# A change to a kernel

A Trainium2 kernel in Tile. Each change is traced through the code before it is run; then its result is given, and at the end why.

## The inputs

From the reference program:

~~~python
D_MODEL = 1024
BATCH = 1
SEQ = 256
DEPTH = 2
N_MIXERS = 3
DEEPNORM_ALPHA = (2.0 * DEPTH) ** 0.25
DEEPNORM_BETA = (8.0 * DEPTH) ** -0.25
LN_EPS = 1e-5
NEG_INF = -1e30
CONV_KERNEL = 31
SHORT_KERNEL = 3
NSA_HEADS = 16
NSA_KV_HEADS = 4
NSA_GROUP = NSA_HEADS // NSA_KV_HEADS
HEAD_DIM = D_MODEL // NSA_HEADS
CMP_BLOCK = 32
CMP_STRIDE = 16
SLC_BLOCK = 64
SLC_TOP_N = 16
SLC_FORCED_LOCAL = 2
FORCE_BONUS = 1e4
WINDOW = 512
PHI_HIDDEN = 2 * HEAD_DIM
NSA_QBLK = 64
NSA_IN_COLS = NSA_HEADS * HEAD_DIM + 6 * NSA_KV_HEADS * HEAD_DIM + 3 * NSA_HEADS
D_FF = 2816
N_EXPERTS = 8
TOP_K = 2
D_FF_EXPERT = 3584
kernel_name = "hybrid_conformer_shortconv_nsa_moe_deepnorm"
_drawn_inputs = setup_inputs
def setup_inputs(seed: int = 0) -> dict:
    key = jax.random.key(seed)
    ks = iter(jax.random.split(key, 40))
    f32 = jnp.float32
    D, dh = D_MODEL, HEAD_DIM
    nA, nB, nC = _count(N_MIXERS, 0), _count(N_MIXERS, 1), _count(N_MIXERS, 2)
    nDense, nMoE = _count(2, 0), _count(2, 1)
    def nrm(shape, scale):
        return jax.random.normal(next(ks), shape, f32) * scale
    def gain(shape):
        return 1.0 + nrm(shape, 0.02)
    beta = DEEPNORM_BETA
    return {
        "x": nrm((BATCH, SEQ, D), 1.0),
        "ln_mix_g": gain((DEPTH, D)),
        "ln_mix_b": nrm((DEPTH, D), 0.02),
        "ln_ffn_g": gain((DEPTH, D)),
        "ln_ffn_b": nrm((DEPTH, D), 0.02),
        "conf_w_in": nrm((nA, D, 2 * D), D ** -0.5),
        "conf_w_dw": nrm((nA, CONV_KERNEL, D), CONV_KERNEL ** -0.5),
        "conf_b_dw": nrm((nA, D), 0.02),
        "conf_ln_g": gain((nA, D)),
        "conf_ln_b": nrm((nA, D), 0.02),
        "conf_w_out": nrm((nA, D, D), beta * D ** -0.5),
        "sc_w_in": nrm((nB, D, 3 * D), D ** -0.5),
        "sc_w_conv": nrm((nB, SHORT_KERNEL, D), SHORT_KERNEL ** -0.5),
        "sc_w_out": nrm((nB, D, D), beta * D ** -0.5),
        "nsa_w_in": nrm((nC, D, NSA_IN_COLS), D ** -0.5),
        "nsa_pe_k": nrm((nC, CMP_BLOCK, dh), 0.1),
        "nsa_pe_v": nrm((nC, CMP_BLOCK, dh), 0.1),
        "nsa_wk1": nrm((nC, CMP_BLOCK * dh, PHI_HIDDEN), (CMP_BLOCK * dh) ** -0.5),
        "nsa_wk2": nrm((nC, PHI_HIDDEN, dh), PHI_HIDDEN ** -0.5),
        "nsa_wv1": nrm((nC, CMP_BLOCK * dh, PHI_HIDDEN), (CMP_BLOCK * dh) ** -0.5),
        "nsa_wv2": nrm((nC, PHI_HIDDEN, dh), PHI_HIDDEN ** -0.5),
        "nsa_w_out": nrm((nC, D, D), beta * D ** -0.5),
        "ffn_w_gate": nrm((nDense, D, D_FF), D ** -0.5),
        "ffn_w_up": nrm((nDense, D, D_FF), D ** -0.5),
        "ffn_w_down": nrm((nDense, D_FF, D), beta * D_FF ** -0.5),
        "moe_w_router": nrm((nMoE, D, N_EXPERTS), D ** -0.5),
        "moe_w_gate": nrm((nMoE, N_EXPERTS, D, D_FF_EXPERT), D ** -0.5),
        "moe_w_up": nrm((nMoE, N_EXPERTS, D, D_FF_EXPERT), D ** -0.5),
        "moe_w_down": nrm((nMoE, N_EXPERTS, D_FF_EXPERT, D), beta * D_FF_EXPERT ** -0.5),
    }
def setup_inputs(seed=0):
    import zlib
    import numpy as np
    out = dict(_drawn_inputs(seed))
    spreads = {}
    factors = {'conf_b_dw': 4.2, 'conf_ln_g': 8.0, 'conf_ln_b': 6.562}
    for name, (base, spread) in spreads.items():
        noise = np.random.default_rng([zlib.crc32(name.encode()), seed]).standard_normal(out[name].shape)
        drawn = base * np.exp(spread * noise) if base else spread * noise
        out[name] = __import__('jax').numpy.asarray(drawn.astype(out[name].dtype))
    for name, factor in factors.items():
        out[name] = (out[name] * factor).astype(out[name].dtype)
    return out
~~~

## The kernel

This version passes the check below.

~~~python
import numpy as np
from contextlib import ExitStack
import concourse.bass as bass
import concourse.bacc as bacc
import concourse.tile as tile
from concourse import bass_utils, mybir
from concourse.bass import ds
from concourse.masks import make_identity
F32 = mybir.dt.float32
F32R = mybir.dt.float32r
I32 = mybir.dt.int32
AF = mybir.ActivationFunctionType
ALU = mybir.AluOpType
AX = mybir.AxisListType
PSUM = bass.MemoryType.PSUM
P = 128
D = 1024
KD = D // P
T = 256
NB = T // P
DEPTH = 2
ALPHA = (2.0 * DEPTH) ** 0.25
EPS = 1e-5
CK = 31
SK = 3
DFF = 2816
NF = DFF // P
NE = 8
DFE = 3584
NCH = DFE // 512
CAP = 128
FAR = 1.0e6
BIG = 3.0e38
NVEC = CK + 3 + SK
RAW = 5
RAW2 = 3
HL = 8
N_PE = [7, 7, 7, 7, 7, 7, 7, 9]
N_POOL = [3, 3, 3, 3, 3, 3, 3, 0]
PE_TAPS = [list(range(2, 2 + n)) for n in N_PE]
POOL_TAPS = [list(range(CK - n, CK)) for n in N_POOL]
DG = 16
HELD = 3
HOOK = 3
EARLY = (0, 2, 4)
RW = [18, 2, 11, 3]
ZW = [12, 2]
PRE0 = 4
N_WARM = [9, 3, 3]
class Stream:
    def __init__(self, nc, hlp, fill, total):
        self.nc, self.hlp, self.fill, self.total = nc, hlp, fill, total
        self.raw, self.hl = {}, {}
        self.nload = self.nprep = self.nfree = 0
        self.sub, self.look, self.groups = nc.vector, HL, 2
    def load(self, src, n=1):
        for _ in range(n):
            if self.nload < self.total:
                t = src()
                if len(t) == 1 and self.nload not in (0, self.total - 1):
                    self.fill(self.nload, t[0], slice(0, 2048))
                    t = [t[0][:, c * 1024:(c + 1) * 1024] for c in range(2)]
                else:
                    if len(t) == 1:
                        t = [t[0][:, c * 1024:(c + 1) * 1024] for c in range(2)]
                    for c in range(2):
                        self.fill(self.nload, t[c], slice(c * 1024, (c + 1) * 1024))
                self.raw[self.nload] = (t, src)
                self.nload += 1
    def once(self):
        self.raw[self.nload - 1] = (self.raw[self.nload - 1][0], None)
    def done(self, n=1):
        self.nfree += n
        self.prep(self.nfree + self.look)
    def prep(self, upto, parts=1):
        nc = self.nc
        while self.nprep < min(upto, 2 * self.total):
            i, c = divmod(self.nprep, 2)
            n = 512 if i == self.total - 1 else 1024 // parts
            g = self.nprep % self.groups
            h = self.hlp.tile([P, 1024], F32R, tag="wh%d" % g, name="wh")
            l = self.hlp.tile([P, 1024], F32R, tag="wl%d" % g, name="wl")
            t, src = self.raw[i]
            for s in [slice(m * n, (m + 1) * n) for m in range(1024 // n)]:
                nc.scalar.copy(h[:, s], t[c][:, s])
                self.sub.tensor_sub(l[:, s], t[c][:, s], h[:, s].bitcast(F32))
            self.hl[self.nprep] = (h, l)
            self.hl.pop(self.nprep - HL, None)
            if c == 1:
                del self.raw[i]
                if src:
                    self.load(src)
            self.nprep += 1
    def w(self, i, c0, n):
        h, l = self.hl[2 * i + c0 // 1024]
        s = slice(c0 % 1024, c0 % 1024 + n)
        return h[:, s], l[:, s]
def build(nc, tc, a, out):
    with ExitStack() as ctx:
        pool = lambda n, b=1, **k: ctx.enter_context(tc.tile_pool(name=n, bufs=b, **k))
        rawp, hlp = pool("raw", RAW), pool("hl", HL // 2)
        cp, sp, xp, keep = pool("const"), pool("small", 4), pool("x", 2), pool("keep")
        ps = {}
        def banks(c, **n):
            for k, v in n.items():
                ps[k] = c.enter_context(tc.tile_pool(name="ps" + k, bufs=v, space=PSUM))
        ctx.enter_context(tc.manual_schedule())
        def bankA():
            return ps["A"].tile([P, 512], F32, tag="A", name="A")
        def bankB():
            return ps["B"].tile([P, 512], F32, tag="B", name="B")
        def bankT():
            return ps["T"].tile([P, 512], F32, tag="T", name="T")
        n_ci, n_co, n_sc, n_lead, n_last = 8, 4, 12, 3, 3
        ffn_order = []
        for f in range(NF):
            ffn_order.append(("ffn_gu", f))
            if f % 2 == 1 and 3 <= f and (f - 3) // 2 < NF // 2 - n_last:
                ffn_order.append(("ffn_dn", (f - 3) // 2))
        ffn_order += [("ffn_dn", t) for t in range(NF // 2 - n_last, NF // 2)]
        moe_order = []
        for q in range(NE * NCH + 1):
            if q < NE * NCH:
                moe_order += [("mg", q, 0), ("mg", q, 1), ("mu", q, 0), ("mu", q, 1)]
            if q >= 1:
                moe_order += [("md", q - 1, 0), ("md", q - 1, 1)]
        order = ([("conf_in", f) for f in range(n_ci)] + [("conf_out", t) for t in range(n_co)]
                 + ffn_order + [("sc_in", t) for t in range(n_sc)] + [("sc_out", t) for t in range(n_co)]
                 + moe_order)
        def fill(i, t, s):
            o = order[i]
            if len(o) == 2:
                nc.sync.dma_start(t, a[o[0]][o[1]][:, s])
            else:
                nc.sync.dma_start(t, a[o[0]][o[1] // NCH, o[1] % NCH, o[2]][:, s])
        x = [xp.tile([P, D], F32, tag="x0", name="x") for b in range(NB)]
        ones = cp.tile([P, P], F32, name="ones")
        nc.vector.memset(ones, 1.0)
        mhalf = cp.tile([P, 1], F32, name="mhalf")
        nc.vector.memset(mhalf, -0.5)
        nc.scalar.activation(mhalf, mhalf, AF.Sigmoid)
        nc.vector.memset(mhalf, -0.5)
        for b in range(NB):
            nc.sync.dma_start(x[b], a["x"][b * P:(b + 1) * P, :])
        ring = lambda p: lambda: [p.tile([P, 2048], F32, tag="raw", name="raw")]
        spare = lambda: [hlp.tile([P, 1024], F32, tag=t, name="raw") for t in ("wh1", "wl1")]
        st = Stream(nc, hlp, fill, len(order))
        st.load(ring(rawp))
        vec = cp.tile([P, KD, NVEC], F32, name="vec")
        nc.sync.dma_start(vec, a["vec"])
        st.load(ring(rawp), RAW - 1)
        wr = cp.tile([P, KD, NE], F32, name="wr")
        ident = cp.tile([P, P], F32, name="ident")
        make_identity(nc, ident)
        rev = cp.tile([P, NE], F32, name="rev")
        nc.gpsimd.iota(rev, pattern=[[-1, NE]], base=NE, channel_multiplier=0,
                       allow_small_or_imprecise_dtypes=True)
        iota = cp.tile([P, CAP], F32, name="iota")
        nc.gpsimd.iota(iota, pattern=[[1, CAP]], base=0, channel_multiplier=0,
                       allow_small_or_imprecise_dtypes=True)
        tri = cp.tile([P, P], F32, name="tri")
        nc.gpsimd.iota(tri, pattern=[[1, P]], base=0, channel_multiplier=-1,
                       allow_small_or_imprecise_dtypes=True)
        nc.vector.tensor_scalar(tri, tri, 0.0, None, op0=ALU.is_gt)
        lnv = []
        def next_lnv(eng=nc.sync):
            i = len(lnv)
            g = cp.tile([P, D], F32, tag="lng", name="lng")
            bb = cp.tile([P, D], F32, tag="lnb", name="lnb")
            for t, j in ((g, 2 * i), (bb, 2 * i + 1)):
                eng.dma_start(t, a["lnv"][j:j + 1, :].partition_broadcast(P).rearrange("p a d -> p (a d)"))
            lnv.append((g, bb))
        def acc3(out, lhs, rhs, first, last):
            nc.tensor.matmul(out, lhs[0], rhs[0], start=first, stop=False)
            nc.tensor.matmul(out, lhs[0], rhs[1], start=False, stop=False)
            nc.tensor.matmul(out, lhs[1], rhs[0], start=False, stop=last)
        def table(func):
            nc.scalar.activation(mhalf, mhalf, func)
            nc.gpsimd.memset(mhalf, -0.5)
        def warm(bk, n):
            for _ in range(n):
                nc.tensor.matmul(bk[:, 0:P], ones, ones, start=True, stop=True)
        def split(dst_h, dst_l, src):
            nc.scalar.copy(dst_h, src)
            nc.vector.tensor_sub(dst_l, src, dst_h.bitcast(F32))
        def cut(xt, k, b=None):
            s = slice(0, T) if b is None else slice(b * P, (b + 1) * P)
            return xt[0][:, k, s], xt[1][:, k, s]
        halves = [slice(0, 512), slice(512, 1024)]
        def moments(s):
            mv = sp.tile([P, 2], F32, tag="mv", name="mv")
            nc.vector.bn_aggr(mv, s)
            ve = sp.tile([P, 1], F32, tag="ve", name="ve")
            nc.vector.tensor_scalar(ve, mv[:, 1:2], EPS, None, op0=ALU.add)
            rs = sp.tile([P, 1], F32, tag="rs", name="rs")
            nc.gpsimd.tensor_tensor(rs, ve, mhalf, op=ALU.pow)
            return mv[:, 0:1], rs
        def new_stats(n):
            return sp.tile([P, n, 6], F32, tag="bn%d" % n, name="bn")
        def layer_norm(r, s, dst, i):
            mu, rs = moments(s)
            g, bb = lnv[i]
            for h in halves:
                nc.vector.scalar_tensor_tensor(r[:, h], r[:, h], mu, g[:, h], op0=ALU.subtract, op1=ALU.mult)
                nc.vector.scalar_tensor_tensor(dst[:, h], r[:, h], rs, bb[:, h], op0=ALU.mult, op1=ALU.add)
        def ln_tiles():
            return xp.tile([P, D], F32, tag="r", name="r", bufs=1), new_stats(2)
        def ln_half(xb, bk, h, r, s):
            nc.vector.scalar_tensor_tensor(r[:, halves[h]], xb[:, halves[h]], ALPHA, bk[h],
                                           op0=ALU.mult, op1=ALU.add)
            nc.vector.bn_stats(s[:, h, :], r[:, halves[h]])
        def ln_finish(r, s, i):
            dst = xp.tile([P, D], F32, tag="x%d" % ((i + 1) % 2), name="x")
            layer_norm(r, s, dst, i)
            return dst
        def post_ln(xb, bk, i):
            r, s = ln_tiles()
            for h in range(2):
                ln_half(xb, bk, h, r, s)
            return ln_finish(r, s, i)
        def transpose_half(src, k0, bank=bankT):
            pt = bank()
            for j in range(4):
                nc.tensor.transpose(pt[:, j * P:(j + 1) * P], src[:, (k0 + j) * P:(k0 + j + 1) * P], ident)
            return pt.rearrange("p (k t) -> p k t", k=4)
        def transpose_split(src, b, xt, bank=bankT):
            for k0 in (0, 4):
                pt = transpose_half(src, k0, bank)
                s = (slice(None), slice(k0, k0 + 4), slice(b * P, (b + 1) * P))
                split(xt[0][s], xt[1][s], pt)
        def new_xt(p):
            return tuple(p.tile([P, KD, T], F32R, tag=t, name=t, bufs=1) for t in ("xth", "xtl"))
        def rows_mm(i, kk, lhs, bk, first, last):
            for h in range(2):
                acc3(bk[h], lhs, st.w(i, kk * D + h * 512, 512), first, last)
        def project(base, xt, xs, i, mid, early, last, part=None):
            eager = part is not None
            ys = [None, None]
            for b in range(NB):
                bk = [bankB(), bankB()] if eager and b == 1 else [bankA(), bankA()]
                r, s = ln_tiles()
                if eager or b == 0:
                    for k in range(KD):
                        rows_mm(base + k // 2, k % 2, cut(xt, k, b), bk, k == 0, k == KD - 1)
                        if eager:
                            part(b, k)
                        if b == 1:
                            if k == KD - 3:
                                mid(0, ys[0])
                            if k < KD - 2:
                                st.done()
                    for h in range(2):
                        ln_half(xs[b], bk, h, r, s)
                else:
                    for h in range(2):
                        for k in range(KD):
                            acc3(bk[h], cut(xt, k, b), st.w(base + k // 2, (k % 2) * D + h * 512, 512),
                                 k == 0, k == KD - 1)
                            if h == 1:
                                mid(0, ys[0], k)
                                if k in EARLY:
                                    st.prep(st.nprep + 1)
                        ln_half(xs[b], bk, h, r, s)
                ys[b] = ln_finish(r, s, i)
                if b == 0:
                    early(ys[0])
            last(lambda: mid(1, ys[1]))
            st.done(2 if eager else 2 * n_co)
            return ys
        def lead(base, n, pool, xt):
            tm = {}
            def block(b, bank, post=None, hook=lambda: None):
                for t in range(n):
                    bk = bank()[:, 0:2 * P]
                    for k in range(KD):
                        acc3(bk, cut(xt, k, b), st.w(base + t, k * 2 * P, 2 * P), k == 0, k == KD - 1)
                        if k == HOOK and t == n - 1:
                            hook()
                        if b == NB - 1 and k == KD // 2 - 1:
                            st.done()
                    tm[t, b] = pool.tile([P, 2 * P], F32, tag="tm", name="tm", bufs=2 * n)
                    nc.scalar.copy(tm[t, b], bk)
                    if b == NB - 1 and t >= 1:
                        post(t - 1)
                    if b == NB - 1:
                        st.done()
                if b == NB - 1:
                    post(n - 1)
            def place(t, i, dst):
                for b in range(NB):
                    nc.tensor.transpose(dst[:, b * P:(b + 1) * P], tm[t, b][:, i * P:(i + 1) * P], ident)
            return block, place
        def small(n, shape, dt=F32):
            return cp.tile(shape, dt, tag=n, name=n)
        def pair(n, shape):
            return [small(n + str(b), shape) for b in range(NB)]
        sel, gate, posm = (small(n, [P, NB, NE]) for n in ("sel", "gate", "posm"))
        ma, mb, o1, o2 = pair("ma", [P, 1]), pair("mb", [P, 1]), pair("o1", [P, NE]), pair("o2", [P, NE])
        e2 = small("e2", [P, NB])
        def scope(name, **nb):
            c = ExitStack()
            p = c.enter_context(tc.tile_pool(name=name, bufs=2))
            banks(c, **nb)
            return c, p
        dc, dp = scope("dense")
        base = 0
        ac, ap = scope("conv", A=2, B=4, T=2)
        xt = new_xt(keep)
        wb = bankA()
        for b in range(NB):
            warm(wb, N_WARM[b])
            transpose_split(x[b], b, xt, bankB)
        warm(wb, N_WARM[2])
        st.prep(2, 2)
        upad = ap.tile([P, KD, T + CK - 1], F32, name="upad", bufs=1)
        nc.gpsimd.memset(upad[:, :, 0:CK - 1], 0.0)
        ctok = [xp.tile([P, D], F32, tag="r", name="ctok", bufs=1), xp.tile([P, D], F32, tag="x1", name="ctok")]
        cst = [new_stats(KD) for b in range(NB)]
        def conv_diag(f):
            dgs = []
            for j in PE_TAPS[f]:
                dg = ap.tile([P, P], F32, tag="dg", name="dg", bufs=DG)
                nc.scalar.mul(dg, ident, vec[:, f, j:j + 1])
                dgs.append(dg)
            return dgs
        def conv_taps(f, dgs):
            pt = bankT()
            for n, (j, dg) in enumerate(zip(PE_TAPS[f], dgs)):
                for b in range(NB):
                    nc.tensor.matmul(pt[:, b * P:(b + 1) * P], upad[:, f, j + b * P:j + (b + 1) * P], dg,
                                     start=(n == 0 and b == 0), stop=False)
            return pt
        def conv_dve(f):
            pa = [bankB()[:, 0:T] for m in range(2)]
            acc = [ap.tile([P, T], F32, tag="acc%d" % m, name="acc") for m in range(2)]
            prods = [ap.tile([P, T], F32, tag="pr%d" % min(n, 1), name="pr", bufs=1 + min(n, 1))
                     for n in range(len(POOL_TAPS[f]))]
            nc.scalar.activation(pa[0], upad[:, f, 0:T], AF.Identity, scale=vec[:, f, 0:1],
                                 bias=vec[:, f, CK:CK + 1])
            nc.scalar.mul(pa[1], upad[:, f, 1:1 + T], vec[:, f, 1:2])
            js = [j for j in range(2, CK) if j not in PE_TAPS[f] + POOL_TAPS[f]]
            def run(lo, hi):
                for n in range(lo, hi):
                    j = js[n]
                    dst = acc[n % 2] if n >= len(js) - 2 else pa[n % 2]
                    nc.vector.scalar_tensor_tensor(dst, upad[:, f, j:j + T], vec[:, f, j:j + 1], pa[n % 2],
                                                   op0=ALU.mult, op1=ALU.add)
            cut = len(js) - HELD if f < n_ci - 1 else len(js)
            def extra():
                for n, j in enumerate(POOL_TAPS[f]):
                    nc.scalar.mul(prods[n], upad[:, f, j:j + T], vec[:, f, j:j + 1])
                    if n:
                        nc.gpsimd.tensor_add(prods[0], prods[0], prods[n])
            def finish():
                run(cut, len(js))
                m = (len(js) - 2) % 2
                for pr in prods[0:1]:
                    nc.gpsimd.tensor_add(acc[m], acc[m], pr)
            run(0, cut)
            return acc, finish, extra
        def conv_tail(f, pt, acc):
            for m in range(2):
                for b in range(NB):
                    nc.tensor.matmul(pt[:, b * P:(b + 1) * P], acc[m][:, b * P:(b + 1) * P], ident,
                                     start=False, stop=(m == 1 and b == NB - 1))
            for b in range(NB):
                nc.scalar.copy(ctok[b][:, f * P:(f + 1) * P], pt[:, b * P:(b + 1) * P])
        def conv_stats(f, *bl):
            for b in bl:
                nc.vector.bn_stats(cst[b][:, f, :], ctok[b][:, f * P:(f + 1) * P])
        accs, pts, dgs = {}, {}, {}
        held = lambda: None
        for f in range(n_ci + 2):
            if f < n_ci:
                dgs[f] = conv_diag(f)
                pm = bankA()
                for g in range(2):
                    o = pm[:, g * T:(g + 1) * T]
                    if f == 0:
                        for lo in range(0, KD, 4):
                            for k in range(lo, lo + 4):
                                (wh, wl), (xh, xl) = st.w(0, g * D + k * P, P), cut(xt, k)
                                nc.tensor.matmul(o, wh, xh, start=(k == 0), stop=False)
                                nc.tensor.matmul(o, wh, xl, start=False, stop=False)
                            for k in range(lo, lo + 4):
                                wl, xh = st.w(0, g * D + k * P, P)[1], cut(xt, k)[0]
                                nc.tensor.matmul(o, wl, xh, start=False, stop=(k == KD - 1))
                    else:
                        for k in range(KD):
                            acc3(o, st.w(base + f, g * D + k * P, P), cut(xt, k), k == 0, k == KD - 1)
                if f == 0:
                    st.prep(PRE0)
                    st.sub = nc.gpsimd
                sg = dp.tile([P, T], F32, tag="sg", name="sg")
                nc.scalar.activation(sg, pm[:, 0:T], AF.Sigmoid)
                nc.vector.tensor_mul(upad[:, f, CK - 1:], pm[:, T:2 * T], sg)
                held()
                accs[f], held, extra = conv_dve(f)
            if f == n_ci:
                table(AF.Silu)
            if 1 <= f <= n_ci:
                pts[f - 1] = conv_taps(f - 1, dgs.pop(f - 1))
            if f >= 2:
                conv_tail(f - 2, pts.pop(f - 2), accs.pop(f - 2))
                conv_stats(f - 2, *range(NB if f < n_ci + 1 else 1))
            if f < n_ci:
                st.nfree += 2
                st.prep(st.nfree + HL - 2)
                extra()
            if f == 4:
                next_lnv()
                nc.sync.dma_start(wr, a["wr"])
        st.sub = nc.vector
        base += n_ci
        zt = new_xt(ap)
        mom = {}
        def normed(b, k0, n):
            c = ctok[b][:, k0 * P:(k0 + n) * P]
            mu, rs = mom[b]
            nc.vector.tensor_scalar(c, c, mu, rs, op0=ALU.subtract, op1=ALU.mult)
        def activated(b, k0, n):
            pt = bankT()
            for j in range(n):
                nc.tensor.transpose(pt[:, j * P:(j + 1) * P], ctok[b][:, (k0 + j) * P:(k0 + j + 1) * P], ident)
            sl = ap.tile([P, 4, P], F32, tag="sl", name="sl")
            for j in range(n):
                k = k0 + j
                nc.scalar.activation(sl[:, j, :], pt[:, j * P:(j + 1) * P], AF.Silu,
                                     bias=vec[:, k, CK + 2:CK + 3], scale=vec[:, k, CK + 1:CK + 2])
            s = (slice(None), slice(k0, k0 + n), slice(b * P, (b + 1) * P))
            nc.vector.tensor_copy(zt[0][s], sl[:, 0:n, :])
            nc.vector.tensor_sub(zt[1][s], sl[:, 0:n, :], zt[0][s].bitcast(F32))
        wb = bankA()
        warm(wb, ZW[0])
        mom[0] = moments(cst[0])
        conv_stats(n_ci - 1, 1)
        normed(0, 0, 2)
        normed(0, 2, 2)
        activated(0, 0, 2)
        warm(wb, ZW[1])
        normed(0, 4, 4)
        activated(0, 2, 2)
        mom[1] = moments(cst[1])
        normed(1, 0, 4)
        def z_part(b, k):
            if b == 0 and k == 0:
                activated(0, 4, 4)
                normed(1, 4, 4)
            if b == 0 and k == 1:
                st.done(0)
            if b == 0 and k == 3:
                activated(1, 0, 4)
            if b == 0 and k == 5:
                activated(1, 4, 4)
        xt = new_xt(keep)
        hs = {}
        def hidden(f, pm):
            sg = dp.tile([P, T], F32, tag="sg", name="sg")
            nc.scalar.activation(sg, pm[:, 0:T], AF.Silu)
            hf = dp.tile([P, T], F32, tag="hf", name="hf")
            nc.vector.tensor_mul(hf, sg, pm[:, T:2 * T])
            hh = fp.tile([P, T], F32R, tag="hh", name="hh", bufs=7)
            hl = fp.tile([P, T], F32R, tag="hl", name="hl", bufs=7)
            split(hh, hl, hf)
            hs[f] = (hh, hl)
        def post(t):
            pm = bankB()
            for g in range(2):
                place(t, g, pm[:, g * T:(g + 1) * T])
            hidden(t, pm)
        block, place = lead(base + n_co, n_lead, dp, xt)
        x1 = project(base, zt, x, 0, lambda b, y: transpose_split(y, b, xt), lambda y: None,
                     lambda hook: block(0, bankB, hook=hook), z_part)
        next_lnv()
        ac.close()
        fc, fp = scope("ffn", A=4, B=2, T=2)
        block(1, bankA, post)
        base += n_co
        dn = [[bankA(), bankA()] for b in range(NB)]
        def down(f, i, bl, hook=lambda: None):
            for kk in range(2):
                if kk == 1:
                    hook()
                k = 2 * f + kk
                for b in bl:
                    bs = slice(b * P, (b + 1) * P)
                    rows_mm(base + i, kk, [h[:, bs] for h in hs[k]], dn[b], k == 0, k == NF - 1)
                if bl[-1] == 1 and k < NF - 2:
                    st.done()
        for i, (kind, f) in enumerate(ffn_order[:-n_last]):
            if i < n_lead:
                continue
            if kind == "ffn_gu":
                pm = bankB()
                for k in range(KD):
                    for g in range(2):
                        acc3(pm[:, g * T:(g + 1) * T], st.w(base + i, k * 2 * P + g * P, P), cut(xt, k),
                             k == 0 and g == 0, k == KD - 1 and g == 1)
                    if k == KD // 2 - 1:
                        st.done()
                hidden(f, pm)
                st.done()
            else:
                down(f, i, [0, 1])
        nl = len(ffn_order)
        x2 = [None, None]
        xt = new_xt(keep)
        for b in range(NB):
            for m in range(n_last, 0, -1):
                down(NF // 2 - m, nl - m, [b],
                     (lambda: transpose_split(x2[0], 0, xt)) if b == 1 and m == 2 else lambda: None)
            x2[b] = post_ln(x1[b], dn[b], 1)
        base += nl
        next_lnv()
        fc.close()
        dc.close()
        rawq = pool("raw2", RAW2)
        st.load(ring(rawq), RAW2)
        sc, scp = scope("short", A=4, B=2, T=2)
        block, place = lead(base, n_lead, scp, xt)
        block(0, bankB, hook=lambda: transpose_split(x2[1], 1, xt))
        st.done(2)
        chp = scp.tile([P, 2, T + SK - 1], F32, name="chp", bufs=1)
        nc.gpsimd.memset(chp[:, :, 0:SK - 1], 0.0)
        yt = new_xt(scp)
        def conv_gate(f, dsts):
            cs = scp.tile([P, T], F32, tag="sg", name="sg")
            nc.scalar.copy(cs, dsts[0])
            ch = chp[:, f % 2, :]
            nc.vector.tensor_mul(ch[:, SK - 1:], cs, dsts[1])
            yc = scp.tile([P, T], F32, tag="hf", name="hf")
            nc.vector.tensor_scalar(yc, ch[:, 0:T], vec[:, f, CK + 3:CK + 4], None, op0=ALU.mult)
            for j in range(1, SK):
                nc.vector.scalar_tensor_tensor(yc, ch[:, j:j + T], vec[:, f, CK + 3 + j:CK + 4 + j], yc,
                                               op0=ALU.mult, op1=ALU.add)
            nc.vector.tensor_mul(yc, yc, dsts[2])
            split(yt[0][:, f, :], yt[1][:, f, :], yc)
        sd = {}
        def dst(m):
            f, i = m // 3, m % 3
            if i == 0:
                pc, pb = bankA(), bankA()
                sd[f] = [pc[:, 0:T], pc[:, T:2 * T], pb[:, 0:T]]
            return sd[f][i]
        def finish(m):
            if m % 3 == 2:
                conv_gate(m // 3, sd.pop(m // 3))
        def post(t):
            for i in range(2):
                place(t, i, dst(2 * t + i))
                finish(2 * t + i)
        block(1, bankB, post)
        for t in range(n_lead, n_sc):
            ds_ = [dst(2 * t), dst(2 * t + 1)]
            shared = (2 * t) % 3 == 0
            for k in range(KD):
                for j in range(2):
                    acc3(ds_[j], st.w(base + t, k * 2 * P + j * P, P), cut(xt, k),
                         k == 0 and not (shared and j == 1), k == KD - 1 and not (shared and j == 0))
                if k == KD // 2 - 1 and t < n_sc - 2:
                    st.done()
            finish(2 * t)
            finish(2 * t + 1)
            if t < n_sc - 2:
                st.done()
        st.done(4)
        base += n_sc
        pp = bankT()
        xfs = {}
        def route(b, y, k=None):
            if k in (None, 1):
                route_t(b, y)
            if k in (None, 4):
                route_x(b)
        def route_t(b, y):
            if b == 1:
                wb = bankA()
                xfs["w"] = wb
                warm(wb, RW[0])
                nc.tensor.matmul(pp[:, 0:NE], tri, sel[:, 0, :], start=True, stop=False)
                for j in (1, 2):
                    nc.tensor.matmul(pp[:, j * NE:(j + 1) * NE], ones, sel[:, 0, :], start=False, stop=False)
            xf = [scp.tile([P, 2, P], F32, tag="tm", name="xf", bufs=2 * n_lead) for _ in range(KD // 2)]
            for k0 in (0, 4):
                pt = transpose_half(y, k0, bankA)
                for m in range(2):
                    nc.scalar.copy(xf[k0 // 2 + m], pt[:, 2 * m:2 * m + 2, :])
                if b == 1:
                    warm(wb, RW[1])
            xfs[b] = xf
        def route_x(b):
            xf = xfs[b]
            L = bankB()[:, 0:NE]
            for k in range(KD):
                nc.tensor.matmul(L, xf[k // 2][:, k % 2, :], wr[:, k, :], start=(k == 0), stop=(k == KD - 1))
            t1, l2 = small("t1", [P, NE]), small("l2", [P, NE])
            ia, ib = small("ia", [P, 1]), small("ib", [P, 1])
            nc.vector.reduce_max(ma[b], L, axis=AX.X)
            nc.vector.scalar_tensor_tensor(t1, L, ma[b], rev, op0=ALU.is_equal, op1=ALU.mult)
            nc.vector.reduce_max(ia, t1, axis=AX.X)
            nc.vector.tensor_scalar(o1[b], rev, ia, None, op0=ALU.is_equal)
            nc.vector.scalar_tensor_tensor(l2, o1[b], -BIG, L, op0=ALU.mult, op1=ALU.add)
            nc.vector.reduce_max(mb[b], l2, axis=AX.X)
            nc.vector.scalar_tensor_tensor(t1, l2, mb[b], rev, op0=ALU.is_equal, op1=ALU.mult)
            nc.vector.reduce_max(ib, t1, axis=AX.X)
            nc.vector.tensor_scalar(o2[b], rev, ib, None, op0=ALU.is_equal)
            nc.vector.tensor_add(sel[:, b, :], o1[b], o2[b])
            if b == 1:
                wb = xfs["w"]
                warm(wb, RW[2])
                nc.tensor.matmul(pp[:, NE:2 * NE], tri, sel[:, 1, :], start=False, stop=False)
                nc.tensor.matmul(pp[:, 2 * NE:3 * NE], ones, sel[:, 1, :], start=False, stop=True)
                warm(wb, RW[3])
            nc.vector.tensor_scalar(posm[:, b, :], sel[:, b, :], -FAR, FAR, op0=ALU.mult, op1=ALU.add)
            nc.vector.tensor_sub(e2[:, b:b + 1], mb[b], ma[b])
        xk = new_xt(keep)
        x3h, x3l = ([t.rearrange("p k t -> p (k t)")[:, b * D:(b + 1) * D] for b in range(NB)] for t in xk)
        def split3(b, y):
            split(x3h[b], x3l[b], y)
        st.sub, st.look, st.groups = nc.gpsimd, HL // 2, 1
        x3 = project(base, yt, x2, 2, route, lambda y: split3(0, y), lambda hook: hook())
        nc.vector.tensor_add(posm, posm, pp[:, 0:2 * NE].rearrange("p (b e) -> p b e", b=NB))
        over = small("over", [P, NE])
        nc.vector.tensor_scalar(over, pp[:, 2 * NE:3 * NE], float(CAP), None, op0=ALU.is_gt)
        base += n_co
        next_lnv(nc.scalar)
        st.load(spare, HL // 2)
        st.load(lambda: [xp.tile([P, D], F32, tag="x0", name="raw") for c in range(2)])
        st.once()
        sc.close()
        banks(ctx, A=3, B=2, T=3)
        mp = pool("moe")
        def one_hot(cols):
            oh = [mp.tile([P, 2 * CAP], F32R, tag="oh%d" % b, name="oh") for b in range(NB)]
            for i, c in enumerate(cols):
                for b in range(NB):
                    nc.vector.tensor_scalar(oh[b][:, i * CAP:(i + 1) * CAP], iota, c[b], None, op0=ALU.is_equal)
            return oh
        def gather(oh, n, both=False):
            xe = [mp.tile([P, KD, 2 * CAP], F32R, tag=t, name=t) for t in ("xeh", "xel")]
            w = n * CAP
            def part(k0, hl):
                pt = bankT()[:, 0:2 * w]
                for j in range(2):
                    for b in range(NB):
                        nc.tensor.matmul(pt[:, j * w:(j + 1) * w],
                                         (x3h, x3l)[hl][b][:, (k0 + j) * P:(k0 + j + 1) * P], oh[b][:, 0:w],
                                         start=(b == 0), stop=(b == NB - 1))
                pv = pt.rearrange("p (k t) -> p k t", k=2)
                if both and hl == 0:
                    nc.vector.tensor_copy(xe[hl][:, k0:k0 + 2, 0:w], pv)
                else:
                    nc.scalar.copy(xe[hl][:, k0:k0 + 2, 0:w], pv)
            parts = [lambda k0=k0, hl=hl: part(k0, hl) for k0 in range(0, KD, 2) for hl in range(2)]
            return [[x[:, :, i * CAP:(i + 1) * CAP] for x in xe] for i in range(n)], parts
        def turn_hot(oh, n):
            oht = mp.tile([P, 2, NB, P], F32R, tag="oht", name="oht")
            def trans():
                pt = bankT()[:, 0:n * NB * P]
                for i in range(n):
                    for b in range(NB):
                        m = i * NB + b
                        nc.tensor.transpose(pt[:, m * P:(m + 1) * P], oh[b][:, i * CAP:(i + 1) * CAP].bitcast(F32),
                                            ident)
                nc.scalar.copy(oht[:, 0:n, :, :], pt.rearrange("p (i b t) -> p i b t", i=n, b=NB))
            return [oht[:, i, :, :] for i in range(n)], trans
        def up_proj(bk, xe, s, i, mid, act, free=True):
            for hf in range(2):
                for kk in range(4):
                    k = hf * 4 + kk
                    acc3(bk, (xe[0][:, k, :], xe[1][:, k, :]), s.w(i + hf, kk * 512, 512), k == 0, k == KD - 1)
                    if k == KD - 1:
                        r = act()
                    if kk % 2 == 1 and free:
                        s.done()
                    if k == 3:
                        mid()
            return r
        def hidden_t(hid, ht=None):
            pt = bankT()
            for j in range(4):
                nc.tensor.transpose(pt[:, j * P:(j + 1) * P], hid[:, j * P:(j + 1) * P], ident)
            ht = ht or [mp.tile([P, 512], F32R, tag=t, name=t) for t in ("hth", "htl")]
            split(ht[0], ht[1], pt)
            return ht
        def down_mm(py, ht, c, s, i, j, h):
            js = slice(j * P, (j + 1) * P)
            acc3(py[h], (ht[0][:, js], ht[1][:, js]), s.w(i + j // 2, (j % 2) * D + h * 512, 512),
                 c == 0 and j == 0, c == NCH - 1 and j == 3)
        def down_proj(py, ht, c, s, i, act, free=4, each=lambda j: None):
            for j in range(4):
                for h in range(2):
                    down_mm(py, ht, c, s, i, j, h)
                if j == 3:
                    act()
                else:
                    each(j)
                if j >= 4 - free:
                    s.done()
        ysh, ysl = [xp.tile([P, D], F32R, tag="x0", name="ys") for _ in range(2)]
        def evacuate(py, h):
            split(ysh[:, halves[h]], ysl[:, halves[h]], py[h])
        def scatter(oht, gcols, h):
            def part(b):
                s = halves[h]
                pt = bankT()
                nc.tensor.matmul(pt, oht[:, b, :], ysh[:, s], start=True, stop=False)
                nc.tensor.matmul(pt, oht[:, b, :], ysl[:, s], start=False, stop=True)
                nc.vector.scalar_tensor_tensor(oacc[b][:, s], pt, gcols[b], oacc[b][:, s],
                                               op0=ALU.mult, op1=ALU.add)
            return [lambda b=b: part(b) for b in range(NB)]
        def act_gate(bk):
            sg = mp.tile([P, 512], F32, tag="sgm", name="sgm")
            nc.scalar.activation(sg, bk, AF.Silu)
            return sg
        def act_up(sg, bk):
            hid = mp.tile([P, 512], F32, tag="hid", name="hid")
            nc.vector.tensor_mul(hid, sg, bk)
            return hid
        NQ = NE * NCH
        pcols = lambda e: [posm[:, b, e:e + 1] for b in range(NB)]
        gcols = lambda e: [gate[:, b, e:e + 1] for b in range(NB)]
        xes, ohts, gp, todo = {}, {}, [], []
        oh = one_hot([pcols(0), pcols(1)])
        split3(1, x3[1])
        (xes[0], xes[1]), parts = gather(oh, 2, True)
        for p in parts:
            p()
        st.sub = nc.vector
        oacc = x3
        nov, novi = small("nov", [P, 1]), small("novi", [P, 1], I32)
        def gates():
            nc.scalar.activation(e2, e2, AF.Exp)
            for b in range(NB):
                g1, g2, t1 = small("g1", [P, 1]), small("g2", [P, 1]), small("t1", [P, NE])
                nc.vector.tensor_scalar(g1, e2[:, b:b + 1], 1.0, None, op0=ALU.add)
                nc.vector.reciprocal(g1, g1)
                nc.vector.tensor_mul(g2, e2[:, b:b + 1], g1)
                nc.vector.tensor_scalar(t1, o1[b], g1, None, op0=ALU.mult)
                nc.vector.scalar_tensor_tensor(gate[:, b, :], o2[b], g2, t1, op0=ALU.mult, op1=ALU.add)
            nc.vector.reduce_sum(nov, over, axis=AX.X)
            nc.vector.tensor_copy(novi, nov)
        todo += [lambda b=b: nc.scalar.mul(oacc[b], x3[b], ALPHA) for b in range(NB)] + [gates]
        def one():
            if todo:
                todo.pop(0)()
        def some(j=0):
            for _ in range(2):
                if gp:
                    gp.pop(0)()
        hid_prev, py, ht = None, None, None
        rb, hts = [[None, None] for b in range(NB)], []
        def begin(b, h, bank):
            rb[b][h] = bank()
            nc.tensor.matmul(rb[b][h], ident, oacc[b][:, halves[h]], start=True, stop=False)
        gsl = small("gsl", [P, 1])
        def slot_gates():
            pt = bankT()[:, 0:1]
            for b in range(NB):
                nc.tensor.matmul(pt, oh[b][:, CAP:2 * CAP].bitcast(F32), gate[:, b, NE - 1:NE],
                                 start=(b == 0), stop=(b == NB - 1))
            nc.scalar.copy(gsl, pt)
        def turn(q):
            nonlocal ht
            if q >= 1:
                ht = hidden_t(hid_prev)
        idx = base
        for q in range(NQ):
            if True:
                e, c = q // NCH, q % NCH
                pg, pu = bankA(), bankA()
                sg = up_proj(pg, xes[e], st, idx, lambda: turn(q), lambda: act_gate(pg))
                one()
                hid = up_proj(pu, xes[e], st, idx + 2, lambda: None, lambda: act_up(sg, pu))
                idx += 4
            if q < NQ:
                hid_prev = hid
                if c == 2 and e % 2 == 1 and e + 1 < NE:
                    oh = one_hot([pcols(e + 1), pcols(e + 2)])
                if c == NCH - 1 and e % 2 == 1 and e + 1 < NE:
                    (xes[e + 1], xes[e + 2]), gp = gather(oh, 2)
                if c == 1 and e % 2 == 0:
                    (ohts[e], ohts[e + 1]), trans = turn_hot(oh, 2)
                    todo.append(trans)
                if c == 3 and e == NE - 1:
                    todo.append(slot_gates)
                if c in (4, 5) and e == NE - 1:
                    todo.append(lambda: begin(0, c - 4, bankT))
                if q == NQ - 1:
                    todo.append(lambda: begin(1, 0, bankA))
            one()
            some()
            if q >= 1:
                ep, cc = (q - 1) // NCH, (q - 1) % NCH
                if cc == 0:
                    py = [bankB(), bankB()]
                hp = ht
                def flush():
                    if cc == NCH - 1:
                        for h in range(2):
                            evacuate(py, h)
                        for h in range(2):
                            todo.extend(scatter(ohts.pop(ep) if h else ohts[ep], gcols(ep), h))
                def ending(j):
                    if j == 0:
                        hl = xp.tile([P, D], F32R, tag="r", name="hl", bufs=1)
                        hts.extend(hidden_t(hid, [hl[:, 0:512], hl[:, 512:1024]]))
                    if j == 2:
                        begin(1, 1, bankA)
                if q < NQ:
                    down_proj(py, hp, cc, st, idx, flush, each=ending if q == NQ - 1 else some)
                    idx += 2
        for j in range(4):
            for h in range(2):
                down_mm(py, hts, NCH - 1, st, idx, j, h)
            st.done()
        for h in range(2):
            s = halves[h]
            nc.scalar.mul(ysh[:, s], py[h], gsl)
            nc.vector.scalar_tensor_tensor(ysl[:, s], py[h], gsl, ysh[:, s].bitcast(F32),
                                           op0=ALU.mult, op1=ALU.subtract)
            for b in range(NB):
                nc.tensor.matmul(rb[b][h], ohts[NE - 1][:, b, :], ysh[:, s], start=False, stop=False)
                nc.tensor.matmul(rb[b][h], ohts[NE - 1][:, b, :], ysl[:, s], start=False, stop=True)
        def final(src):
            for b in range(NB):
                st_ = new_stats(2)
                for h in range(2):
                    nc.vector.bn_stats(st_[:, h, :], src[b][h])
                mu, rs = moments(st_)
                g, bb = lnv[3]
                fin = [mp.tile([P, 512], F32, tag=t, name="fin") for t in (("sgm", "hid"), ("hth", "htl"))[b]]
                for h in range(2):
                    nc.vector.scalar_tensor_tensor(fin[h], src[b][h], mu, g[:, halves[h]],
                                                   op0=ALU.subtract, op1=ALU.mult)
                for h in range(2):
                    nc.vector.scalar_tensor_tensor(fin[h], fin[h], rs, bb[:, halves[h]], op0=ALU.mult, op1=ALU.add)
                    nc.sync.dma_start(out[b * P:(b + 1) * P, halves[h]], fin[h])
        final(rb)
        for b in range(NB):
            for h in range(2):
                nc.scalar.copy(oacc[b][:, halves[h]], rb[b][h])
        n = nc.values_load(novi[0:1, 0:1], min_val=0, max_val=3,
                           skip_runtime_bounds_check_because="two of 256 tokens' choices fill at most 3 experts past 128")
        with tc.For_i(0, n, 1):
            tt, cc_ = small("tt", [P, NE]), small("cc", [P, 1])
            ei, sv = small("ei", [P, 1], I32), small("sv", [P, NE])
            nc.vector.tensor_mul(tt, over, rev)
            nc.vector.reduce_max(cc_, tt, axis=AX.X)
            nc.vector.tensor_scalar(ei, cc_, -1.0, float(NE), op0=ALU.mult, op1=ALU.add)
            nc.vector.tensor_scalar(sv, rev, cc_, None, op0=ALU.is_equal)
            nc.vector.tensor_sub(over, over, sv)
            px, gx = small("px", [P, NB]), small("gx", [P, NB])
            for b in range(NB):
                nc.vector.tensor_mul(tt, sv, posm[:, b, :])
                nc.vector.reduce_sum(px[:, b:b + 1], tt, axis=AX.X)
                nc.vector.tensor_mul(tt, sv, gate[:, b, :])
                nc.vector.reduce_sum(gx[:, b:b + 1], tt, axis=AX.X)
            nc.vector.tensor_scalar(px, px, -float(CAP), None, op0=ALU.add)
            er = nc.sync.value_load(ei[0:1, 0:1], min_val=0, max_val=NE - 1)
            torder = []
            for c in range(NCH):
                torder += [("mg", c, 0), ("mg", c, 1), ("mu", c, 0), ("mu", c, 1), ("md", c, 0), ("md", c, 1)]
            def tfill(i, t, s):
                k, c, hf = torder[i]
                nc.sync.dma_start(t, a[k][ds(er, 1), c, hf].rearrange("a p c -> p (a c)")[:, s])
            ts = Stream(nc, hlp, tfill, len(torder))
            ts.load(ring(rawp), RAW)
            ts.prep(HL)
            oh = one_hot([[px[:, b:b + 1] for b in range(NB)]])
            (xe,), parts = gather(oh, 1)
            (oht,), trans = turn_hot(oh, 1)
            for p in parts + [trans]:
                p()
            py = [bankB(), bankB()]
            for c in range(NCH):
                pg, pu = bankA(), bankA()
                sg = up_proj(pg, xe, ts, 6 * c, lambda: None, lambda: act_gate(pg))
                hid = up_proj(pu, xe, ts, 6 * c + 2, lambda: None, lambda: act_up(sg, pu))
                down_proj(py, hidden_t(hid), c, ts, 6 * c + 4, lambda: None)
            for h in range(2):
                evacuate(py, h)
                for p in scatter(oht, [gx[:, b:b + 1] for b in range(NB)], h):
                    p()
            final([[oacc[b][:, h] for h in halves] for b in range(NB)])
def layout(i):
    f = lambda k: np.asarray(i[k])
    arr = {}
    arr["x"] = f("x").reshape(T, D)
    arr["conf_in"] = f("conf_w_in")[0].reshape(KD, P, 2, KD, P)[:, :, ::-1].transpose(3, 1, 2, 0, 4).reshape(KD, P, 2048)
    rows = lambda w: w.reshape(-1, 2, P, D).transpose(0, 2, 1, 3).reshape(-1, P, 2048)
    arr["conf_out"] = rows(f("conf_w_out")[0])
    gu = np.stack([f("ffn_w_gate")[0], f("ffn_w_up")[0]])
    arr["ffn_gu"] = gu.reshape(2, KD, P, NF, P).transpose(3, 2, 1, 0, 4).reshape(NF, P, 2048)
    arr["ffn_dn"] = rows(f("ffn_w_down")[0])
    sc = f("sc_w_in")[0].reshape(KD, P, 3, KD, P)[:, :, [1, 2, 0]].transpose(3, 2, 1, 0, 4)
    arr["sc_in"] = sc.reshape(12, 2, P, KD, P).transpose(0, 2, 3, 1, 4).reshape(12, P, 2048)
    arr["sc_out"] = rows(f("sc_w_out")[0])
    cols = lambda w: w.reshape(NE, 2, 4, P, NCH, 512).transpose(0, 4, 1, 3, 2, 5).reshape(NE, NCH, 2, P, 2048)
    arr["mg"] = cols(f("moe_w_gate")[0])
    arr["mu"] = cols(f("moe_w_up")[0])
    arr["md"] = (f("moe_w_down")[0].reshape(NE, NCH, 2, 2, P, D).transpose(0, 1, 2, 4, 3, 5)
                 .reshape(NE, NCH, 2, P, 2048))
    vec = np.concatenate([f("conf_w_dw")[0], f("conf_b_dw"), f("conf_ln_g"), f("conf_ln_b"), f("sc_w_conv")[0]])
    arr["vec"] = vec.reshape(NVEC, KD, P).transpose(2, 1, 0)
    arr["wr"] = f("moe_w_router")[0].reshape(KD, P, NE).transpose(1, 0, 2)
    mg, mb_, fg, fb = f("ln_mix_g"), f("ln_mix_b"), f("ln_ffn_g"), f("ln_ffn_b")
    arr["lnv"] = np.stack([mg[0], mb_[0], fg[0], fb[0], mg[1], mb_[1], fg[1], fb[1]])
    return {k: np.ascontiguousarray(v) for k, v in arr.items()}
def kernel(**inputs):
    arr = layout(inputs)
    nc = bacc.Bacc("TRN2", target_bir_lowering=False, num_devices=1)
    a = {k: nc.dram_tensor(k, v.shape, F32, kind="ExternalInput").ap() for k, v in arr.items()}
    o = nc.dram_tensor("out_0_dram", (T, D), F32, kind="ExternalOutput").ap()
    with tile.TileContext(nc) as tc:
        build(nc, tc, a, o)
    if not nc.is_finalized():
        nc.finalize()
    r = bass_utils.run_bass_kernel_spmd(nc, [arr], core_ids=[0])
    return np.asarray(r.results[0]["out_0_dram"]).reshape(1, T, D)
~~~

## The check

Each version is built for the chip and then run in the instruction-level simulator with its race detector on. The run must end, and the outputs must be finite and agree with the reference within bounds. A version can fail by a data race, a semaphore race, a deadlock, NaN or inf, wrong values, a read of memory that it has not written, or a refusal by the build. The simulator fills memory that was never written with NaN and refuses most reads of bytes that still belong to an earlier tile. Tile gives a tile its slot at its first write; tiles of one tag take their slots in the order in which the code first writes them, while other ready work may be reordered; a deadlock over slots is found when the kernel is built.

## Change 1, to the kernel above

~~~diff
--- before.py
+++ after.py
@@ -111,7 +111,7 @@
             return ps["B"].tile([P, 512], F32, tag="B", name="B")
         def bankT():
             return ps["T"].tile([P, 512], F32, tag="T", name="T")
-        n_ci, n_co, n_sc, n_lead, n_last = 8, 4, 12, 3, 3
+        n_ci, n_co, n_sc, n_lead, n_last = 8, 4, 12, 3, 4
         ffn_order = []
         for f in range(NF):
             ffn_order.append(("ffn_gu", f))
@@ -248,7 +248,9 @@
                             if k == KD - 3:
                                 mid(0, ys[0])
                             if k < KD - 2:
+                                st.sub = nc.gpsimd if k >= 2 else nc.vector
                                 st.done()
+                                st.sub = nc.vector
                     for h in range(2):
                         ln_half(xs[b], bk, h, r, s)
                 else:
~~~

### Trace

1. Hunk list.
 - Hunk A: `n_last` goes 3 → 4. It touches `ffn_order`, the slice `ffn_order[:-n_last]`, the closing `for m in range(n_last, 0, -1)`, the lifetimes of tags `hh`/`hl` (`bufs=7`), and the weight halves in `wh0/wh1/wl0/wl1` (4 slots each).
 - Hunk B: in `project`, branch `b == 1`, `st.sub` becomes `nc.gpsimd` for k = 2..5 around `st.done()`, then `nc.vector`. It moves the `wl` subtraction to another engine.

2. Order indices under hunk A. NF = 22, so NF//2 = 11. The condition `(f - 3) // 2 < 11 - 4` admits f = 3, 5, ..., 15, giving dn 0..6. The tail adds `range(7, 11)`, four entries. The total is 22 + 7 + 4 = 33 as before. `ffn_order[:-4]` stops after gu 21, and `nl - m` for m = 4..1 gives 29..32, paired with `NF // 2 - m` = 7..10. The first entries stay gu 0, 1, 2, because dn 0 comes after gu 3, so `n_lead = 3` holds. Indices and DRAM order agree.

3. Do the weight halves fit? With `bl = [0]` no `st.done()` runs, so all four down tiles must be resident for b = 0: 4 × 2 = 8 halves. Each earlier gu or dn entry frees two halves, and the look-ahead is `HL` = 8, so `nprep = nfree + 8` covers exactly halves 58..65 of this phase. The two groups have `HL // 2` = 4 slots each, which holds four even and four odd halves. `self.hl.pop(self.nprep - HL, None)` keeps the newest eight entries, so half 58 is still in the dictionary. In the b = 1 pass, `done` runs for k = 14..19, each after the matmuls of that half. The fit is exact, and it closes.

4. Do the hidden tiles fit? `hidden(f, pm)` creates `hh` and `hl` with `bufs=7` and stores `hs[f]`. Down entry f reads `hs[2f]` and `hs[2f+1]`.
 - First trips: gu 0..3 make four pairs, then dn 0 reads 0 and 1. That fits.
 - Middle: after gu 9, dn 3 reads 6 and 7. Pairs 6..9 are in use, four of seven.
 - End: dn 6 follows gu 15 and reads 12 and 13. Then gu 16..21 run with no down between them. Pairs 14..21 are unread, eight pairs against seven slots.
 With the old value dn 7 followed gu 17, leaving 16..21, six pairs.

5. Can pair 21 simply wait for pair 14? Its first write is `nc.scalar.copy(dst_h, src)` in `split`, and it needs a slot. Pairs 14..20 hold all seven, and the oldest is 14. Its readers are the matmuls of dn 7, and there are two passes, because the closing loop is `for b in range(NB): for m in range(n_last, 0, -1): down(..., [b], ...)`. TensorE receives:
 - b = 0: dn 7 (14, 15), dn 8 (16, 17), dn 9 (18, 19), dn 10 (20, 21);
 - b = 1: dn 7 (14, 15), dn 8, dn 9, dn 10.
 Pair 14 is released only after b = 1 of dn 7.

6. Does that close a cycle? The write of pair 21 waits for b = 1 of dn 7. On TensorE that work stands behind b = 0 of dn 10, whose k = 21 matmuls read `hs[21]`. The Trainium skill states that matmuls start and complete in program order; only weight loads are pulled ahead. Those k = 21 matmuls wait for the write of pair 21. So the cycle is write 21 → release 14 → b = 1 dn 7 → b = 0 dn 10 → write 21. Pairs 15..20 offer no escape, as each is also read by the b = 1 pass.

7. Could reordering lift b = 1 of dn 7 ahead? `dn[1]` is a separate pair of banks and its operands 14 and 15 are ready, so data alone would allow it. But the build runs under `ctx.enter_context(tc.manual_schedule())`, which reads as keeping the written order, though its body is not printed. This is the only opening found.

8. Hunk B. `project` takes this branch at b = 1 only when `eager`, which is the first call, since `z_part` is passed there. `st.sub` was already `nc.vector` before it, so the restore is right. The third `project` has `part=None` and its gpsimd setting survives. `tensor_sub` on gpsimd reads `t[c]` and `h`, both SBUF, and writes `l` in SBUF, with no PSUM operand; semaphores come from dependency tracking. The b = 0 `rs` power op on gpsimd comes before these subtractions in written order and waits for the b = 0 matmuls, whose weight halves are prepared earlier, so no cycle arises. This hunk closes.

9. Weighing. Indices, weight slots and the engine switch hold. The hidden tiles need eight live pairs in seven slots, and the two-pass ending places the release behind the consumer of the eighth pair. In written order the circular wait does not depend on data or timing, and no wrong value or stale read can precede it. The forecast is a slot deadlock over `hh`, found at build.

Verdict before the run: it deadlocks (chance of passing: 3 in 100).

### Result

The version deadlocked.

~~~text
DeadlockException: Deadlock detected!
Tile hh_3351 (needed by I-3353, InstTensorCopy from kernel.py::184) is waiting for a slot of tag 'hh' (without tag= or offset=, a tile's tag is its name) of pool 'ffn' (bufs=7); all of that tag's slots are held by hh_2848, hh_2915, hh_3016, hh_3083, hh_3150, hh_3217, hh_3284.
Tile raw_3359 (needed by I-3360, InstDMACopy from kernel.py::133) is waiting for a slot of tag 'raw' (without tag= or offset=, a tile's tag is its name) of pool 'raw' (bufs=5); all of that tag's slots are held by raw_3024, raw_3091, raw_3158, raw_3225, raw_3292.
If the tiles on a line above must be live at the same time, raise bufs= for their tag or give some of them another tag.
  line 917, in kernel: with tile.TileContext(nc) as tc:
~~~

## Trying a fix

Steps 4 to 6 found it: hh_3351 is pair 21, and the seven holders hh_2848 to hh_3284 are pairs 14 to 20. The repair needs an eighth slot for `hh`, and likewise for `hl`, which has the same `bufs=7`; `n_last = 4` can then stay.

~~~diff
--- before.py
+++ after.py
@@ -462,6 +462,6 @@
             hf = dp.tile([P, T], F32, tag="hf", name="hf")
             nc.vector.tensor_mul(hf, sg, pm[:, T:2 * T])
-            hh = fp.tile([P, T], F32R, tag="hh", name="hh", bufs=7)
-            hl = fp.tile([P, T], F32R, tag="hl", name="hl", bufs=7)
+            hh = fp.tile([P, T], F32R, tag="hh", name="hh", bufs=8)
+            hl = fp.tile([P, T], F32R, tag="hl", name="hl", bufs=8)
             split(hh, hl, hf)
             hs[f] = (hh, hl)
~~~

Pairs 14 to 21 fill eight slots; pairs 20 and 21 take those of 12 and 13, which dn 6 released earlier. The `raw_3359` wait should vanish, since its release lies behind the blocked write. Pool `ffn` grows from 14 to 16 KiB per partition, well under the roughly 44 KiB of the closed `conv` pool. Pool `short` then overlaps its last 2 KiB, a wait on finished work. A second hidden fault is the remaining risk. Chance of passing: 93 in 100.

The patched version passed the check.

The run confirms that eight slots hold the tail's pairs and that the `raw` wait vanished; the patched version was not run on a chip. The patch cures the fault without adding order and keeps both hunks. It gives up 2 KiB per partition. The overlap with `short` is a guess, as it rests on pool placement that is not printed. The gpsimd hunk was not tested alone.

## Why change 1 failed

The rule is that a tile can be written only once a slot of its tag is free, and a slot is freed only after its holder's last use. It comes from the message and from Tile's slot rule. Before the change, dn 7 followed gu 17 and freed two pairs early, so six pairs met seven slots at the tail and the two-pass ending could not close a cycle.

On a chip. The build stops while the instructions are being ordered, so no program exists and nothing reaches a chip.

The trace in hindsight. The forecast was right. Steps 4 to 6 decided it, and they hold on a recount.

Step 8 is false in "The third `project`": `project` is called twice, and the call with `part=None` is the second, with layer-norm index 2.

Step 7 rested on the unprinted body of `manual_schedule`; the result shows that no reordering rescued the build. The trace did not foresee the `raw` wait. The patched version keeps the gpsimd hunk and passes with it.

To carry over. When a change delays the consumers of a rotating tag, count at each producer the tiles not yet released, the new one included, against `bufs`. A count above `bufs` is a deadlock only where the release that the new tile waits for stands behind work that needs that tile or that is held up behind its write; elsewhere it is only a wait. If the consumers run in several passes, date each release from the last pass that uses the tile.
